# A change to a kernel

A Trainium2 kernel in Tile. Each change is traced through the code before it is run; then its result is given, and at the end why.

## The inputs

From the reference program:

~~~python
D_MODEL = 1024
BATCH = 1
SEQ = 256
DEPTH = 1
DEC_BATCH = 1
DEC_SEQ = 1024
PAST_LEN = 128
HEAD_DIM = 64
A_HEADS = 8
A_KV_HEADS = 2
A_WINDOW = 128
B_GROUPS = ((128, 1), (512, 4), (2048, 16))
B_HEADS_PER_GROUP = 4
B_HEADS = B_HEADS_PER_GROUP * len(B_GROUPS)
N_BIAS_HEADS = A_HEADS + B_HEADS
REL_BUCKETS = 32
REL_MAX_DISTANCE = 1024
D_FF = 4 * D_MODEL
A_Q = A_HEADS * HEAD_DIM
A_KV = A_KV_HEADS * HEAD_DIM
B_W = B_HEADS * HEAD_DIM
B_OUT = B_HEADS_PER_GROUP * HEAD_DIM
IN_COLS = A_Q + 2 * A_KV + 3 * B_W + 2 * D_MODEL
RMS_EPS = 1e-6
NEG_INF = -1e30
kernel_name = 'hybrid_gated_window_dilated_encoder'
_drawn_inputs = setup_inputs
def setup_inputs(seed: int = 0) -> dict:
    key = jax.random.key(seed)
    ks = jax.random.split(key, 14)
    def nrm(k, shape, scale):
        return scale * jax.random.normal(k, shape, jnp.float32)
    return {
        'x_prompt': nrm(ks[0], (BATCH, SEQ, D_MODEL), 1.0),
        'x_sample': nrm(ks[1], (DEC_BATCH, DEC_SEQ, D_MODEL), 1.0),
        'rel_bias': nrm(ks[2], (REL_BUCKETS, N_BIAS_HEADS), 0.5),
        'g_mix': 1.0 + nrm(ks[3], (DEPTH, D_MODEL), 0.05),
        'w_in': nrm(ks[4], (DEPTH, D_MODEL, IN_COLS), D_MODEL ** -0.5),
        'b_gate': nrm(ks[5], (DEPTH, 2 * D_MODEL), 0.1),
        'w_branch_a': nrm(ks[6], (DEPTH, A_Q, D_MODEL), A_Q ** -0.5),
        'w_branch_b': nrm(ks[7], (DEPTH, B_OUT, D_MODEL), B_OUT ** -0.5),
        'w_out': nrm(ks[8], (DEPTH, D_MODEL, D_MODEL), D_MODEL ** -0.5),
        'attn_sink': nrm(ks[9], (DEPTH, A_HEADS), 0.5),
        'g_mlp': 1.0 + nrm(ks[10], (DEPTH, D_MODEL), 0.05),
        'w_up': nrm(ks[11], (DEPTH, D_MODEL, D_FF), D_MODEL ** -0.5),
        'w_down': nrm(ks[12], (DEPTH, D_FF, D_MODEL), D_FF ** -0.5),
        'g_final': 1.0 + nrm(ks[13], (D_MODEL,), 0.05),
    }
def setup_inputs(seed=0):
    import zlib
    import numpy as np
    out = dict(_drawn_inputs(seed))
    spreads = {}
    factors = {'g_mix': 6.058, 'b_gate': 8.0, 'attn_sink': 8.0, 'g_mlp': 4.64}
    for name, (base, spread) in spreads.items():
        noise = np.random.default_rng([zlib.crc32(name.encode()), seed]).standard_normal(out[name].shape)
        drawn = base * np.exp(spread * noise) if base else spread * noise
        out[name] = __import__('jax').numpy.asarray(drawn.astype(out[name].dtype))
    for name, factor in factors.items():
        out[name] = (out[name] * factor).astype(out[name].dtype)
    return out
~~~

## The kernel

This version passes the check below. Parts that the changes do not touch are left out, as marked.

~~~python
from contextlib import ExitStack
import numpy as np
import concourse.bass as bass
import concourse.tile as tile
from concourse import mybir
from concourse._compat import with_exitstack
from concourse.masks import make_identity
F32 = mybir.dt.float32
F32R = mybir.dt.float32r
AF = mybir.ActivationFunctionType
ALU = mybir.AluOpType
P = 128
D = 1024
KC = D // P
NS, NP = 1024, 256
T = NS + NP
NT = T // P
BLOCKS = ((0, 512), (512, 512), (1024, 256))
HD = 64
AH = 8
BH = 4
FF = 4 * D
EPS = 1e-6
NEG = -1e30
BUCKETS, MAXD = 32, 1024
LINE = 512
ZERO = 255
ROW = 2 * HD + 4
OFF_Q, OFF_K, OFF_V, OFF_G = 768, 1536, 2304, 3072
N_M, N_Q, N_W = 33, 8, 10
# ... lines 31 to 36 stand in the diff
    exact = half // 2
    rel = np.arange(LINE) - ZERO
    hot = np.zeros((BUCKETS + 1, len(LINES), LINE), np.float32)
    for i, (step, window, same, _, _) in enumerate(LINES):
        r = rel * step
# ... lines 42 to 44 left out
        b = np.where((np.abs(rel) <= window) & (rel % same == 0), b, BUCKETS)
# ... lines 46 to 48 left out
    tiles = []
# ... lines 50 to 70 left out
):
# ... lines 72 to 82 left out
    const = ctx.enter_context(tc.tile_pool(name="const", bufs=1))
    dram = ctx.enter_context(tc.tile_pool(name="dram", bufs=1, space=bass.MemoryType.DRAM))
    small = ctx.enter_context(tc.tile_pool(name="small", bufs=4))
    slots = ctx.enter_context(tc.tile_pool(name="slots", bufs=N_M))
    psum = ctx.enter_context(tc.tile_pool(name="psum", bufs=1, space=PSUM))
    def slot(name, shape=(P, D), dt=F32):
        return slots.tile(list(shape), dt, name=name, tag="m", bufs=N_M)
    def wslot(name, shape=(P, D), dt=F32):
        return slots.tile(list(shape), dt, name=name, tag="w", bufs=N_W)
    def bank(tag, name=None):
        return psum.tile([P, 512], F32, name=name or tag, tag=tag, bufs={"mm": 3, "sc": 2, "pt": 2, "pv": 1}[tag])
    class Chunk:
        def __init__(self, name, dt=F32, main=slot):
            self.s = main(name, (P, NS), dt)
            self.p = slots.tile([P, NP], dt, name=name + "p", tag="q", bufs=N_Q)
        def __getitem__(self, i):
            rows, cols = i
# ... lines 100 to 105 stand in the diff
            self.spec = (name, k, dt, make)
            for b in blocks:
                self.block(b)
        def block(self, b):
            name, k, dt, make = self.spec
            n = BLOCKS[b][1]
            per = min(k, 4 * 256 // n)
            for i in range(k // per):
                self.t[b, i] = make(f"{name}_{b}_{i}", (P, per, n), dt)
        def at(self, k, t0, n, nk=1):
            b = min(t0 // 512, 2)
            per = self.t[b, 0].shape[1]
            o = t0 - BLOCKS[b][0]
            a = self.t[b, k // per][:, k % per : k % per + nk, o : o + n]
# ... lines 120 to 128 stand in the diff
            nc.tensor.matmul(ps, a, b, start=i == 0, stop=i == len(seq) - 1)
            if i % 8 == 7:
                yield
    def run(gen):
        for _ in gen:
            pass
    specs, ready = [], []
    def spec_cols(src, c):
        specs.append((src[:, :, c : c + P], (P, KC, P), wslot))
# ... lines 138 to 141 left out
        spec_cols(w_in3, P * c)
    for g in range(3):
        for hp in range(2):
            for off in (OFF_K, OFF_V, OFF_Q):
# ... lines 146 to 152 stand in the diff
        if c % 4 == 0:
            specs.append((w_b3[:, :, P * c : P * c + 4 * P], (P, 2, 4 * P), wslot))
        spec_cols(w_in3, OFF_G + D + P * c)
    n_out = len(specs)
    for h in range(2):
        for i in range(4):
            specs.append((w_out3[:, 2 * i : 2 * i + 2, 512 * h : 512 * h + 512], (P, 2, 512), wslot))
    G = 2
# ... lines 161 to 166 left out
    order += [("d", f) for f in range(G * NG - G, G * NG)]
    for kind, f in order:
        if kind == "u":
            spec_cols(w_up3, P * f)
# ... lines 171 to 182 stand in the diff
        taken[0] += 1
        while len(ready) < min(len(specs), i + 1 + (AHEAD if ahead is None else ahead)):
            prepare()
        return ready[i]
    ident = const.tile([P, P], F32, name="ident")
    make_identity(nc, ident)
    eps = const.tile([P, 1], F32, name="eps")
    nc.vector.memset(eps, EPS)
# ... lines 191 to 196 stand in the diff
        sd = small.tile([P, 1], F32, name="sd")
        nc.scalar.activation(sd, ss, AF.Sqrt, bias=eps, scale=1.0 / D)
        rs = small.tile([P, 1], F32, name="rs")
        nc.vector.reciprocal(rs, sd)
        return rs
    def norm(src, g, make):
        xn = make("xn", (P, D))
        rs = rms(src, xn)
        nc.vector.scalar_tensor_tensor(xn, src, rs, g, op0=ALU.mult, op1=ALU.mult)
        return xn
    def turn(xn, hi, lo, t):
        per = hi.per(P * t)
        for h in range(2):
            ps = bank("pt", "tr")
            for i in range(4):
                k = 4 * h + i
                nc.tensor.transpose(ps[:, P * i : P * (i + 1)], xn[:, P * k : P * (k + 1)], ident)
            p3 = ps.rearrange("p (i q) -> p i q", i=4)
            for i in range(0, 4, per):
                split(hi.at(4 * h + i, P * t, P, per), lo.at(4 * h + i, P * t, P, per), p3[:, i : i + per, :])
    flip = [0]
    def copy(out, in_, scale=None):
        flip[0] ^= 1
        if flip[0]:
            nc.scalar.activation(out, in_, AF.Copy, scale=1.0 if scale is None else scale)
        elif scale is None:
            nc.vector.tensor_copy(out, in_)
# ... lines 224 to 230 stand in the diff
        a = lines[i][:, :, :]
        n = LINES[i][4]
        return bass.AP(a.tensor, a.offset + LINE * lo + ZERO + first, [[n * LINE - 1, P], [LINE, 2], [1, cols]])
    def make_line(i):
        h0, n = LINES[i][3:]
        hs = wslot("hs", (BUCKETS + 1, LINE))
        nc.gpsimd.dma_start(hs, hot[:, i, :])
        ps = bank("sc", "line")
        nc.tensor.matmul(ps[:NH, :], tab, hs, start=True, stop=True)
        ln = wslot("ln", (NH, LINE))
        nc.vector.tensor_copy(ln[:NH, :], ps[:NH, :])
        d = dram.tile([n, LINE], F32, name=f"line{i}")
        nc.gpsimd.dma_start(d, ln[h0 : h0 + n, :])
        wide = dram.tile([P, n, LINE], F32, name=f"wide{i}")
# ... lines 245 to 270 stand in the diff
                h_hi.block(t // 4)
                h_lo.block(t // 4)
            xn = norm(xs[t], gm, slot)
# ... lines 274 to 298 stand in the diff
    nc.vector.tensor_scalar(nsink, nsink, -1.0, None, op0=ALU.mult)
# ... lines 300 to 320 stand in the diff
                ps = bank("pt")
                for i in range(n):
                    nc.tensor.transpose(ps[:, P * i : P * i + P], vt[:, P * (t + i) : P * (t + i + 1)], ident)
                dst = st["v"][0][:, t : t + 4, :] if t < 8 else st["v"][1]
                copy(dst, ps[:, : P * n].rearrange("p (i q) -> p i q", i=n))
                yield
        def v_at(st, t):
            return st["v"][0][:, t, :] if t < 8 else st["v"][1][:, t - 8, :]
# ... lines 329 to 370 stand in the diff
            out = []
            for t in range(NT):
                s0, n = (0, 8) if t < 8 else (8, 2)
                lo, hi = max(t - 1, s0), min(t + 1, s0 + n - 1)
                out.append(([(0, P, P * t, P * lo)], P * (hi - lo + 1), P * (lo - t + 1)))
            return out
        def load_bias(u):
            b = a3("bias", bufs=2)
# ... lines 379 to 381 left out
            g, hp = (u - 4) // 2, (u - 4) % 2
# ... lines 383 to 390 left out
        def rows_out(g, n, gi):
            step = STEPS[g][gi >= NS]
            base, length = (0, NS) if gi < NS else (NS, NP)
            r, j = divmod(gi - base, length // step)
            first = base + r + step * j
            return slice(first, first + step * (n - 1) + 1, step)
        def attend(u, st, bias, flat):
            g, hp = (u - 4) // 2, (u - 4) % 2
            tiles = tiles_of(u)
            live = {}
            def scores(t):
# ... lines 402 to 419 stand in the diff
                    )
                if u < 4:
                    nc.vector.scalar_tensor_tensor(
                        nm, m, -1.0, nsink[:, 2 * u : 2 * u + 2], op0=ALU.mult, op1=ALU.min
                    )
                else:
                    nc.vector.tensor_scalar(nm, m, -1.0, None, op0=ALU.mult)
                for h in range(2):
# ... lines 428 to 459 stand in the diff
                                pv[p0 : p0 + n, HD * h : HD * h + HD],
                                pt[:, 2 * b + h, p0 : p0 + n],
# ... lines 462 to 478 stand in the diff
                    scores(i)
                    yield
                if 0 <= i - 1 < n:
                    transposes(i - 1)
                    yield
# ... lines 484 to 495 stand in the diff
        first_units()
        run(project_unit(0, st))
        bias = load_bias(0)
# ... lines 499 to 504 stand in the diff
                nbias = load_bias(u + 1)
                together(attend(u, st, *bias), project_unit(u + 1, nxt))
            else:
                for _ in attend(u, st, *bias):
                    next(ga)
            st, bias = nxt, nbias
    with ExitStack() as pre:
        late = pre.enter_context(tc.tile_pool(name="late", bufs=2))
        def lslot(name, shape=(P, D), dt=F32, tag="l4"):
            return late.tile(list(shape), dt, name=name, tag=tag, bufs={"l4": 3, "r": 2, "sg": 3}[tag])
        def maker(*makes):
            it = iter(makes)
            return lambda *args: next(it)(*args)
        o_hi = Wide("ohi", 4, F32R, (), make=maker(slot, slot, slot, wslot, slot))
        o_lo = Wide("olo", 4, F32R, (), make=maker(lslot, lslot, lslot, wslot, lslot))
        def fetch_a(b):
            t0, n = BLOCKS[b]
# ... lines 522 to 601 stand in the diff
                                       for k in range(2)])
            sg = sg[:, :n]
            nc.vector.tensor_tensor(sg, ps[:, :n], sg, op=ALU.mult)
            m = mT.at(c, t0, n)
            nc.vector.tensor_tensor(m, m, sg, op=ALU.add)
        def branch_b():
            for c in range(KC):
# ... lines 609 to 620 stand in the diff
            while pending:
                yield from product(*pending.pop(0))
        def steps(main, side, every=1):
# ... lines 624 to 650 stand in the diff
    h_hi, h_lo = Wide("h2hi", KC, F32R, ()), Wide("h2lo", KC, F32R, ())
    with ExitStack() as pre:
        late = pre.enter_context(tc.tile_pool(name="late", bufs=4))
        def lslot(name, shape=(P, D), dt=F32):
            return late.tile(list(shape), dt, name=name, tag="l4", bufs=6)
        for i in (4, 5, 6):
            specs[n_out + i] = specs[n_out + i][:2] + (lslot,)
        gm = slot("gm2")
        nc.sync.dma_start(gm, g_mlp[0].partition_broadcast(P))
        xn = {}
        for hh in range(2):
            sl = slice(512 * hh, 512 * hh + 512)
            ws = [weight(0) for _ in range(4)]
            parts = {}
            def part(t):
                make = wslot if hh else slot
                mhi, mlo = make("mhi", (P, KC, P), F32R), make("mlo", (P, KC, P), F32R)
                per = mT.per(P * t)
# ... lines 669 to 672 left out
            for t in range(NT):
# ... lines 674 to 681 left out
                if hh == 1 and t:
                    if t in (1, 5, 9):
                        h_hi.block(t // 4)
                        h_lo.block(t // 4)
                    turn(xn.pop(t - 1), h_hi, h_lo, t - 1)
                nc.vector.tensor_tensor(x2[t][:, sl], x2[t][:, sl], ps, op=ALU.add)
                if hh == 1:
                    xn[t] = norm(x2[t], gm, wslot)
    with ExitStack() as pre:
# ... lines 691 to 702 stand in the diff
                nc.scalar.activation(r, ps[:, :n], AF.Relu)
                nc.scalar.activation(uh, r, AF.Square)
                nc.gpsimd.tensor_tensor(u, r, r, op=ALU.mult)
                nc.vector.tensor_tensor(ul, u, uh.bitcast(F32), op=ALU.subtract)
            run(project(evac, w, blocks))
# ... lines 708 to 719 stand in the diff
            if kind == "u":
                up(f)
                i += 1
                continue
            i += G
            ws = [weight() for _ in range(G)]
            last = f == FF // P - G
            if last:
                gf = wslot("gf")
                nc.sync.dma_start(gf, g_final.partition_broadcast(P))
            for t in range(NT):
# ... lines 731 to 738 left out
                if last:
                    y = wslot("y")
                    rs = rms(x2[t], y)
# ... lines 742 to 746 left out
def kernel(**inputs):
# ... lines 748 to 751 left out
    for name, a in [(n, inputs[n]) for n in _INS] + [("hot", _constants())]:
        a = np.ascontiguousarray(a)
        arrays[f"in_{name}_dram"] = a
        args.append(nc.dram_tensor(f"in_{name}_dram", a.shape, mybir.dt.from_np(a.dtype), kind="ExternalInput").ap())
    for i, (shape, dtype) in enumerate(_OUTS):
        dt = mybir.dt.from_np(np.dtype(dtype))
        args.append(nc.dram_tensor(f"out_{i}_dram", shape, dt, kind="ExternalOutput").ap())
# ... lines 759 to 762 left out
~~~

## The check

Each version is built for the chip and then run in the instruction-level simulator with its race detector on. The run must end, and the outputs must be finite and agree with the reference within bounds. A version can fail by a data race, a semaphore race, a deadlock, NaN or inf, wrong values, a read of memory that it has not written, or a refusal by the build. The simulator fills memory that was never written with NaN and refuses most reads of bytes that still belong to an earlier tile. Tile gives a tile its slot at its first write; tiles of one tag take their slots in the order in which the code first writes them, while other ready work may be reordered; a deadlock over slots is found when the kernel is built. The race detector takes semaphore waits and drains, with what follows from them, as order. Queue order serves between TensorE's matmuls and transposes, except in the row-tile case below; on another engine it does not order a compute instruction's write after an earlier compute instruction's read, whatever the distance. It also counts as data races, when nothing orders them, two engines on one PSUM bank and 32-partition quadrant, reads included; two matmuls from different row tiles of one tiling mode into one bank and quadrant; and two Pool instructions in which different Q7 cores both read or both write the same 16 partitions, the cores being counted from each operand's start partition. A wait on an engine's compute instruction covers its earlier compute instructions. Most reads of SBUF or PSUM bytes last written under another tensor's name are refused, padding included.

## Change 1, to the kernel above

~~~diff
--- before.py
+++ after.py
@@ -31,6 +31,7 @@
 AHEAD = 1
 LINES = ((1, 128, 1, 0, AH), (1, 64, 1, AH, BH), (4, 64, 1, AH + BH, BH), (2, 128, 2, AH + BH, BH),
          (8, 128, 2, AH + 2 * BH, BH), (2, 512, 8, AH + 2 * BH, BH))
+HALVES = (slice(0, HD), slice(HD, P))
 STEPS = ((1, 1), (4, 2), (8, 2))
 def _constants():
     half = BUCKETS // 2
@@ -100,6 +101,9 @@
             if cols.start >= NS:
                 return self.p[rows, cols.start - NS : cols.stop - NS]
             return self.s[rows, cols]
+    class Pair(Chunk):
+        def __init__(self, s, p):
+            self.s, self.p = s, p
     class Wide:
         def __init__(self, name, k, dt, blocks=(0, 1, 2), make=slot):
             self.t = {}
@@ -120,9 +124,9 @@
             return a[:, 0, :] if nk == 1 else a
         def per(self, t0):
             return self.t[min(t0 // 512, 2), 0].shape[1]
-    def split(hi, lo, src):
+    def split(hi, lo, src, low=None):
         nc.scalar.activation(hi, src, AF.Copy)
-        nc.vector.tensor_tensor(lo, src, hi.bitcast(F32), op=ALU.subtract)
+        (low or nc.vector).tensor_tensor(lo, src, hi.bitcast(F32), op=ALU.subtract)
     def mm3(ps, pairs):
         seq = [x for (lh, ll), (rh, rl) in pairs for x in ((ll, rh), (lh, rl), (lh, rh))]
         for i, (a, b) in enumerate(seq):
@@ -146,7 +150,7 @@
                 spec_cols(w_in3, off + 256 * g + P * hp)
     for c in range(KC):
         spec_cols(w_in3, OFF_G + P * c)
-    for b in range(len(BLOCKS)):
+    for _ in range(2):
         for c in range(0, KC, 2):
             specs.append((w_a3[:, :, P * c : P * c + 2 * P], (P, 4, 2 * P), wslot))
     for c in range(KC):
@@ -171,12 +175,18 @@
         else:
             specs.append((w_down[0, P * f : P * f + P, :], (P, D), wslot))
     taken = [0]
-    def prepare():
-        src, shape, make = specs[len(ready)]
-        raw = wslot("raw", shape)
-        nc.sync.dma_start(raw, src)
+    raws = []
+    def fetch():
+        src, shape, _ = specs[len(raws)]
+        raws.append(wslot("raw", shape))
+        nc.sync.dma_start(raws[-1], src)
+    def prepare(low=None):
+        i = len(ready)
+        while len(raws) <= i:
+            fetch()
+        _, shape, make = specs[i]
         hi, lo = make("whi", shape, F32R), make("wlo", shape, F32R)
-        split(hi, lo, raw)
+        split(hi, lo, raws[i], low)
         ready.append((hi, lo))
     def weight(ahead=None):
         i = taken[0]
@@ -191,6 +201,8 @@
     bg = const.tile([P, 2 * KC], F32, name="bg")
     nsink = const.tile([P, AH], F32, name="nsink")
     tab = const.tile([BUCKETS + 1, AH + 3 * BH], F32, name="tab")
+    nm_a = const.tile([P, AH, NT], F32, name="nm_a")
+    l_a = const.tile([P, AH, NT], F32, name="l_a")
     def rms(src, junk):
         ss = small.tile([P, 1], F32, name="ss")
         nc.scalar.activation(junk, src, AF.Square, accum_out=ss)
@@ -224,7 +236,8 @@
         else:
             nc.vector.tensor_scalar(out, in_, scale, None, op0=ALU.mult)
     NH = AH + 3 * BH
-    scr_a = dram.tile([T, AH * HD], F32, name="scr_a")
+    scr_a = dram.tile([AH * HD, T], F32, name="scr_a")
+    scr_l = dram.tile([AH, T], F32, name="scr_l")
     scr_b = dram.tile([T, 3, 2, ROW], F32, name="scr_b")
     lines = []
     def toeplitz(i, cols, first, lo):
@@ -245,26 +258,24 @@
         nc.gpsimd.dma_start(wide, d[:, :].unsqueeze(0).to_broadcast([P, n, LINE]))
         lines.append(wide)
     h_hi, h_lo = Wide("hhi", KC, F32R, ()), Wide("hlo", KC, F32R, ())
-    ones = wslot("ones", (1, P))
-    nc.vector.memset(ones, 1.0)
-    grow = wslot("grow", (1, D))
-    nc.scalar.dma_start(grow, g_mix)
-    nc.scalar.dma_start(tab[:BUCKETS, :], rel_bias)
-    nc.vector.memset(tab[BUCKETS:, :], NEG)
     xs = {}
     def load_x(ts):
         for t in ts:
             xs[t] = slot("xt")
             nc.sync.dma_start(xs[t], x_rows(t))
-    load_x(range(0, 4))
-    prepare()
-    prepare()
+    gm = slot("gm")
+    load_x((0,))
+    nc.sync.dma_start(gm, g_mix[0].partition_broadcast(P))
+    load_x((1,))
+    fetch()
+    load_x((2, 3))
+    for _ in range(3):
+        fetch()
     load_x(range(4, 8))
-    gm = slot("gm")
-    for h in range(2):
-        ps = bank("mm", "gmp")
-        nc.tensor.matmul(ps, ones, grow[:, 512 * h : 512 * h + 512], start=True, stop=True)
-        nc.vector.tensor_copy(gm[:, 512 * h : 512 * h + 512], ps)
+    nc.scalar.dma_start(tab[:BUCKETS, :], rel_bias)
+    nc.vector.memset(tab[BUCKETS:, :], NEG)
+    warm = small.tile([P, 1], F32, name="sd")
+    nc.scalar.activation(warm, eps, AF.Sqrt)
     def enter(ts):
         for t in ts:
             if t in (0, 4, 8):
@@ -274,25 +285,23 @@
             yield
             turn(xn, h_hi, h_lo, t)
             yield
-    def project(evac, w=None, blocks=(0, 1, 2)):
+    def project(evac, w=None, blocks=BLOCKS):
         hi, lo = w or weight()
-        for b in blocks:
-            t0, n = BLOCKS[b]
+        for t0, n in blocks:
             ps = bank("mm")
             yield from mm3(
                 ps[:, :n],
                 [((hi[:, k, :], lo[:, k, :]), (h_hi.at(k, t0, n), h_lo.at(k, t0, n))) for k in range(KC)],
             )
-            evac(b, ps)
+            evac(t0, n, ps)
     def together(*gens):
         gens = list(gens)
         while gens:
             for g in list(gens):
                 if next(g, gens) is gens:
                     gens.remove(g)
-    run(enter(range(4)))
-    prepare()
-    prepare()
+    run(enter(range(2)))
+    prepare(nc.gpsimd)
     load_x(range(8, 10))
     nc.scalar.dma_start(bg, b_gate[0].rearrange("(k p) -> p k", p=P))
     nc.scalar.dma_start(nsink, sink[0].partition_broadcast(P))
@@ -300,21 +309,32 @@
     mT = Wide("mT", KC, F32, ())
     with ExitStack() as pre:
         att = pre.enter_context(tc.tile_pool(name="att", bufs=3))
-        def a3(name, shape=(P, 2, 3 * P), bufs=3):
-            return att.tile(list(shape), F32, name=name, tag=name, bufs=bufs)
-        def permuted(dst, ps, b, g):
-            t0, n = BLOCKS[b]
-            step = STEPS[g][b == 2]
-            d = dst.p if b == 2 else dst.s
-            j0 = (t0 - (NS if b == 2 else 0)) // step
+        def a3(name, shape=(P, 2, 3 * P), bufs=3, dt=F32):
+            return att.tile(list(shape), dt, name=name, tag=name, bufs=bufs)
+        def permuted(dst, ps, t0, n, g):
+            step = STEPS[g][t0 >= NS]
+            d = dst.p if t0 >= NS else dst.s
+            j0 = t0 % NS // step
             d = d.rearrange("p (r j) -> p r j", r=step)[:, :, j0 : j0 + n // step]
             return d, ps[:, :n].rearrange("p (j r) -> p r j", r=step)
         def into(dst, g, scale=None):
-            return lambda b, ps: copy(*permuted(dst, ps, b, g), scale)
-        def values(st, g, vt=None):
-            if vt is None:
-                vt = Chunk("vt")
-                yield from project(into(vt, g))
+            return lambda t0, n, ps: copy(*permuted(dst, ps, t0, n, g), scale)
+        def queries():
+            return [Chunk("q", F32R) for _ in range(2)]
+        def into_parts(dst):
+            def evac(t0, n, ps):
+                cols = slice(t0, t0 + n)
+                for h in range(2):
+                    r, o = HALVES[h], HALVES[1 - h]
+                    nc.scalar.activation(dst[h][r, cols], ps[r, :n], AF.Copy, scale=0.125)
+                    nc.vector.scalar_tensor_tensor(
+                        dst[h][o, cols], ps[r, :n], 0.125, dst[h][r, cols].bitcast(F32),
+                        op0=ALU.mult, op1=ALU.subtract,
+                    )
+            return evac
+        def values(st, g):
+            vt = Chunk("vt")
+            yield from project(into(vt, g))
             st["v"] = (slot("v", (P, 8, P)), slots.tile([P, 2, P], F32, name="vp", tag="q", bufs=N_Q))
             for t in range(0, NT, 4):
                 n = min(4, NT - t)
@@ -329,42 +349,54 @@
         shared = {}
         def project_unit(u, st):
             if u < 4:
-                st["k"], st["v"], g = shared["k"][u // 2], shared["v"], 0
-                if u < 2:
-                    st["q"] = shared["q"][u]
-                    return
-            else:
-                g = (u - 4) // 2
-                st["k"] = Chunk("k")
-                yield from project(into(st["k"], g))
-                yield from values(st, g)
+                st["k"], st["v"] = shared["k"][u // 2], shared["v"]
+                if u == 0:
+                    st["q"] = shared["q"]
+                else:
+                    st["q"] = queries()
+                    yield from project(into_parts(st["q"]))
+                return
+            g = (u - 4) // 2
+            st["k"] = Chunk("k")
+            yield from project(into(st["k"], g))
+            yield from values(st, g)
             st["q"] = Chunk("q")
             yield from project(into(st["q"], g, 0.125))
         def first_units():
-            kk = [Chunk(f"kk{i}") for i in range(2)]
+            kp = slot("kp", (P, 4, NP), F32R)
+            kk = [Pair(slot("kk", (P, NS), F32R), kp[:, i, :]) for i in range(4)]
             vt = Chunk("vt")
-            qs = [Chunk("q") for _ in range(2)]
-            shared["k"], shared["q"] = kk, qs
-            def keys(b, ps):
-                t0, n = BLOCKS[b]
+            shared["k"], shared["q"] = (kk[:2], kk[2:]), queries()
+            def keys(t0, n, ps):
                 for i in range(2):
-                    r = slice(HD * i, HD * i + HD)
-                    copy(kk[i][r, t0 : t0 + n], ps[r, :n])
-            jobs = [(weight(0), e) for e in (keys, into(vt, 0), into(qs[0], 0, 0.125), into(qs[1], 0, 0.125))]
-            coming = [enter(range(4, 8)), enter(range(8, 10)), iter(())]
-            for b in range(3):
-                for i, (w, evac) in enumerate(jobs):
-                    for _ in project(evac, w, (b,)):
-                        if b or i:
-                            next(coming[b], None)
+                    r, o = HALVES[i], HALVES[1 - i]
+                    (hi, lo), cols = shared["k"][i], slice(t0, t0 + n)
+                    split(hi[r, cols], lo[r, cols], ps[r, :n])
+                    nc.scalar.activation(hi[o, cols], ps[r, :n], AF.Copy)
+                    nc.vector.tensor_tensor(lo[o, cols], ps[r, :n], hi[r, cols].bitcast(F32), op=ALU.subtract)
+            evacs = (keys, into(vt, 0), into_parts(shared["q"]))
+            ws = []
+            coming = [enter(range(2, 4)), enter(range(4, 8)), enter(range(8, 10)), iter(())]
+            for b, (t0, n) in enumerate(((0, 256), (256, 256), (512, 512), (1024, 256))):
+                for i, evac in enumerate(evacs):
+                    if b == 0:
+                        ws.append(weight(0))
+                        if i < 2:
+                            prepare(nc.gpsimd)
+                    for _ in project(evac, ws[i], ((t0, n),)):
+                        next(coming[b], None)
                 run(coming[b])
-                if b == 0:
+                if b == 1:
                     make_line(0)
-            for i in range(2):
-                r, o = slice(HD * i, HD * i + HD), slice(HD * (1 - i), HD * (1 - i) + HD)
-                for c in (kk[i].s, kk[i].p):
-                    nc.sync.dma_start(c[o, :], c[r, :])
-            run(values(shared, 0, vt))
+            shared["v"] = [slot("va", (P, 4 if t < 8 else 2, 2, 2, HD), F32R) for t in range(0, NT, 4)]
+            for t in range(0, NT, 4):
+                n = min(4, NT - t)
+                ps = bank("pt")
+                for i in range(n):
+                    nc.tensor.transpose(ps[:, P * i : P * i + P], vt[:, P * (t + i) : P * (t + i + 1)], ident)
+                v = shared["v"][t // 4]
+                split(v[:, :, :, 0, :], v[:, :, :, 1, :],
+                      ps[:, : P * n].rearrange("p (i g d) -> p i g d", i=n, g=2))
         def tiles_of(u):
             if u >= 4:
                 return _group_tiles((u - 4) // 2)
@@ -402,18 +434,26 @@
                 pieces, W, c0 = tiles[t]
                 if c0 is None:
                     c0 = flat[t >= 8]
-                s = a3("s")
+                s = a3("s", bufs=4)
                 m = small.tile([P, 2], F32, name="m", tag="m")
                 o = a3("o", (P, ROW))
-                nm, l = o[:, 2 * HD : 2 * HD + 2], o[:, 2 * HD + 2 :]
+                if u < 4:
+                    nm, l = nm_a[:, 2 * u : 2 * u + 2, t], l_a[:, 2 * u : 2 * u + 2, t]
+                else:
+                    nm, l = o[:, 2 * HD : 2 * HD + 2], o[:, 2 * HD + 2 :]
                 for h in range(2):
                     ps = bank("sc")
                     rows = slice(HD * h, HD * h + HD)
                     for p0, n, qa, ka in pieces:
-                        nc.tensor.matmul(
-                            ps[p0 : p0 + n, :W], st["q"][rows, qa : qa + n], st["k"][rows, ka : ka + W],
-                            start=True, stop=True,
-                        )
+                        if u < 4:
+                            q = st["q"][h][:, qa : qa + n]
+                            nc.tensor.matmul(ps[:, :W], q, st["k"][1][:, ka : ka + W], start=True, stop=False)
+                            nc.tensor.matmul(ps[:, :W], q, st["k"][0][:, ka : ka + W], start=False, stop=True)
+                        else:
+                            nc.tensor.matmul(
+                                ps[p0 : p0 + n, :W], st["q"][rows, qa : qa + n], st["k"][rows, ka : ka + W],
+                                start=True, stop=True,
+                            )
                     nc.vector.tensor_tensor_reduce(
                         s[:, h, :W], ps[:, :W], bias[:, h, c0 : c0 + W], 1.0, -3.0e38,
                         op0=ALU.add, op1=ALU.max, accum_out=m[:, h : h + 1],
@@ -428,32 +468,48 @@
                     nc.scalar.activation(
                         s[:, h, :W], s[:, h, :W], AF.Exp, bias=nm[:, h : h + 1], accum_out=l[:, h : h + 1]
                     )
-                if u < 4:
-                    es = small.tile([P, 2], F32, name="es", tag="es")
-                    nc.vector.tensor_tensor(es, nm, nsink[:, 2 * u : 2 * u + 2], op=ALU.subtract)
-                    nc.scalar.activation(es, es, AF.Exp)
-                    nc.vector.tensor_tensor(l, l, es, op=ALU.add)
-                    nc.vector.reciprocal(l, l)
-                live[t] = (s, o, l)
+                live[t] = (s, o)
             def transposes(t):
                 W = tiles[t][1]
-                s, o, l = live[t]
-                pt = a3("pt", (P, 6, P))
+                s, o = live[t]
+                pt = a3("pt", (P, 6, P), bufs=2, dt=F32R if u < 4 else F32)
+                low = s.rearrange("p h (b q) -> p (h b) q", q=P).bitcast(F32R)
                 jobs = [(b, h) for b in range(W // P) for h in range(2)]
-                for i in range(0, len(jobs), 4):
-                    ps = bank("pt")
-                    part = jobs[i : i + 4]
-                    for j, (b, h) in enumerate(part):
-                        nc.tensor.transpose(ps[:, P * j : P * j + P], s[:, h, P * b : P * b + P], ident)
-                    copy(pt[:, i : i + len(part), :], ps[:, : P * len(part)].rearrange("p (i q) -> p i q", i=len(part)))
-                live[t] = (pt, o, l)
+                banks = []
+                for i, (b, h) in enumerate(jobs):
+                    if i % 4 == 0:
+                        banks.append((i, min(len(jobs), i + 4), bank("pt")))
+                    ps = banks[-1][2]
+                    nc.tensor.transpose(ps[:, P * (i % 4) : P * (i % 4) + P], s[:, h, P * b : P * b + P], ident)
+                for i, e, ps in banks:
+                    dst, src = pt[:, i:e, :], ps[:, : P * (e - i)].rearrange("p (i q) -> p i q", q=P)
+                    if u < 4:
+                        split(dst, low[:, i:e, :], src)
+                    else:
+                        copy(dst, src)
+                live[t] = (pt, low, o)
             def values_of(t):
                 pieces, W, _ = tiles[t]
-                pt, o, l = live.pop(t)
+                pt, low, o = live.pop(t)
                 nb = W // P
                 pv = bank("pv")
+                if u < 4:
+                    for b in range(nb):
+                        k = pieces[0][3] // P + b
+                        v = st["v"][k // 4][:, k % 4, u // 2].rearrange("p a d -> p (a d)")
+                        for p in (low, pt):
+                            nc.tensor.matmul(
+                                pv[:, : 2 * P], v, p[:, 2 * b : 2 * b + 2, :].rearrange("p h q -> p (h q)"),
+                                start=b == 0 and p is low, stop=b == nb - 1 and p is pt,
+                            )
+                    for h in range(2):
+                        r, q = HALVES[h], slice(P * h, P * h + P)
+                        nc.scalar.activation(o[r, :P], pv[HALVES[1], q], AF.Copy)
+                        nc.vector.tensor_tensor(o[r, :P], pv[HALVES[0], q], o[r, :P], op=ALU.add)
+                    nc.gpsimd.dma_start(scr_a[P * u : P * u + P, P * t : P * t + P], o[:, :P])
+                    return
                 for h in range(2):
-                    vc = slice(HD * (u // 2), HD * (u // 2) + HD) if u < 4 else slice(HD * h, HD * h + HD)
+                    vc = HALVES[h]
                     for p0, n, qa, ka in pieces:
                         for b in range(nb):
                             nc.tensor.matmul(
@@ -462,17 +518,9 @@
                                 v_at(st, ka // P + b)[:, vc],
                                 start=b == 0, stop=b == nb - 1,
                             )
-                if u < 4:
-                    nc.vector.tensor_tensor(
-                        o[:, : 2 * HD].rearrange("p (h d) -> p h d", h=2),
-                        pv[:, : 2 * HD].rearrange("p (h d) -> p h d", h=2),
-                        l.unsqueeze(2).to_broadcast([P, 2, HD]), op=ALU.mult,
-                    )
-                    nc.gpsimd.dma_start(scr_a[P * t : P * t + P, P * u : P * u + P], o[:, : 2 * HD])
-                else:
-                    copy(o[:, : 2 * HD], pv[:, : 2 * HD])
-                    for p0, n, qa, ka in pieces:
-                        nc.gpsimd.dma_start(scr_b[rows_out(g, n, qa), g, hp, :], o[p0 : p0 + n, :])
+                copy(o[:, : 2 * HD], pv[:, : 2 * HD])
+                for p0, n, qa, ka in pieces:
+                    nc.gpsimd.dma_start(scr_b[rows_out(g, n, qa), g, hp, :], o[p0 : p0 + n, :])
             n = len(tiles)
             for i in range(n + 2):
                 if i < n:
@@ -484,12 +532,22 @@
                 if 0 <= i - 2 < n:
                     values_of(i - 2)
                     yield
+        def sums_a():
+            sinks = nsink.unsqueeze(2).to_broadcast([P, AH, NT])
+            nc.vector.tensor_tensor(nm_a, nm_a, sinks, op=ALU.subtract)
+            nc.scalar.activation(nm_a, nm_a, AF.Exp)
+            nc.vector.tensor_tensor(l_a, l_a, nm_a, op=ALU.add)
+            nc.vector.reciprocal(l_a, l_a)
+            ps = bank("pt")
+            nc.tensor.transpose(ps[: AH * NT, :P], l_a.rearrange("p h t -> p (h t)"), ident)
+            rows_l = wslot("rows", (AH * NT, P))
+            nc.vector.tensor_copy(rows_l, ps[: AH * NT, :P])
+            nc.gpsimd.dma_start(scr_l[:, :].rearrange("h (t q) -> (h t) q", q=P), rows_l)
         def gates_a():
             for b in range(3):
                 mT.block(b)
             for c in range(KC):
-                def evac(b, ps, c=c):
-                    t0, n = BLOCKS[b]
+                def evac(t0, n, ps, c=c):
                     nc.scalar.activation(mT.at(c, t0, n), ps[:, :n], AF.Sigmoid, bias=bg[:, c : c + 1])
                 yield from project(evac)
         st = {}
@@ -499,6 +557,8 @@
         ga = gates_a()
         for u in range(10):
             nxt, nbias = {}, None
+            if u == 4:
+                sums_a()
             if u in (1, 3, 4, 5, 6):
                 make_line(len(lines))
             if u < 9:
@@ -522,80 +582,82 @@
             o_hi.block(b)
             o_lo.block(b)
             per = o_hi.per(t0)
-            oas = {}
-            first, last = t0 // P, (t0 + n) // P
-            for t in range(first, last + 1):
-                if t < last:
-                    oas[t] = lslot("oa", (P, AH * HD), tag="r")
-                    nc.gpsimd.dma_start(oas[t], scr_a[P * t : P * t + P, :])
-                    yield
-                if t > first:
-                    oa = oas.pop(t - 1)
-                    ps = bank("pt")
-                    for i in range(4):
-                        nc.tensor.transpose(ps[:, P * i : P * i + P], oa[:, P * i : P * i + P], ident)
-                    p3 = ps.rearrange("p (i q) -> p i q", i=4)
-                    for i in range(0, 4, per):
-                        split(o_hi.at(i, P * (t - 1), P, per), o_lo.at(i, P * (t - 1), P, per), p3[:, i : i + per, :])
-                    yield
-        def branch_a(b):
-            t0, n = BLOCKS[b]
+            scr = scr_a[:, t0 : t0 + n].rearrange("(k p) n -> p k n", p=P)
+            oas, ls = {}, {}
+            for i in range(0, 4, per):
+                oas[i] = wslot("oa", (P, per, n))
+                nc.gpsimd.dma_start(oas[i], scr[:, i : i + per, :])
+                ls[i] = wslot("ls", (P, per, n))
+                for h in range(2):
+                    a = scr_l[:, :]
+                    src = bass.AP(a.tensor, a.offset + (2 * i + h) * T + t0, [[0, HD], [2 * T, per], [1, n]])
+                    nc.gpsimd.dma_start(ls[i][HALVES[h]], src)
+            yield
+            for i in range(0, 4, per):
+                nc.vector.tensor_tensor(oas[i], oas[i], ls[i], op=ALU.mult)
+                split(o_hi.at(i, t0, n, per), o_lo.at(i, t0, n, per), oas[i])
+                yield
+        def branch_a(*blocks):
             for c in range(KC):
                 if c % 2 == 0:
                     hi, lo = weight()
                 cols = slice(P * (c % 2), P * (c % 2) + P)
-                ps = bank("mm")
-                yield from mm3(ps[:, :n], [((hi[:, k, cols], lo[:, k, cols]), (o_hi.at(k, t0, n), o_lo.at(k, t0, n)))
-                                           for k in range(4)])
-                m = mT.at(c, t0, n)
-                nc.vector.tensor_tensor(m, ps[:, :n], m, op=ALU.mult)
-        def merge_groups(ob_hi, ob_lo):
-            rs, os = {}, {}
-            for i in range(NT + 2):
+                for t0, n in blocks:
+                    ps = bank("mm")
+                    yield from mm3(ps[:, :n], [((hi[:, k, cols], lo[:, k, cols]), (o_hi.at(k, t0, n), o_lo.at(k, t0, n)))
+                                               for k in range(4)])
+                    m = mT.at(c, t0, n)
+                    nc.vector.tensor_tensor(m, ps[:, :n], m, op=ALU.mult)
+        merged = {}
+        def merge_groups():
+            rs = {}
+            for i in range(NT + 1):
                 if i < NT:
                     rs[i] = lslot("r", (P, 3, 2, ROW), tag="r")
-                    nc.gpsimd.dma_start(rs[i], scr_b[P * i : P * i + P, :, :, :])
+                    nc.sync.dma_start(rs[i], scr_b[P * i : P * i + P, :, :, :])
                     yield
-                if 0 < i <= NT:
+                if i:
                     r = rs.pop(i - 1)
                     nm, ls = r[:, :, :, 2 * HD : 2 * HD + 2], r[:, :, :, 2 * HD + 2 :]
                     mm = small.tile([P, 2, 2], F32, name="mm_", tag="m")
                     nc.vector.tensor_tensor(mm, nm[:, 0], nm[:, 1], op=ALU.min)
                     nc.vector.tensor_tensor(mm, mm, nm[:, 2], op=ALU.min)
-                    e = small.tile([P, 3, 2, 2], F32, name="e", tag="e")
+                    e = small.tile([P, 3, 2, 2], F32, name="e", tag="e", bufs=2)
                     nc.vector.tensor_tensor(e, mm.unsqueeze(1).to_broadcast([P, 3, 2, 2]), nm, op=ALU.subtract)
                     nc.scalar.activation(e, e, AF.Exp)
-                    z = small.tile([P, 3, 2, 2], F32, name="z", tag="z")
+                    z = small.tile([P, 3, 2, 2], F32, name="z", tag="z", bufs=2)
                     nc.vector.tensor_tensor(z, e, ls, op=ALU.mult)
                     nc.vector.tensor_tensor(z[:, 0], z[:, 0], z[:, 1], op=ALU.add)
                     nc.vector.tensor_tensor(z[:, 0], z[:, 0], z[:, 2], op=ALU.add)
                     nc.vector.reciprocal(z[:, 0], z[:, 0])
                     nc.vector.tensor_tensor(e, e, z[:, 0].unsqueeze(1).to_broadcast([P, 3, 2, 2]), op=ALU.mult)
-                    o = os[i - 1] = wslot("ox", (P, 3, 2, 2, HD))
+                    yield
+                    o = [r[:, g, :, : 2 * HD].rearrange("p a (h d) -> p a h d", h=2) for g in range(3)]
                     for g in range(3):
                         nc.vector.tensor_tensor(
-                            o[:, g], r[:, g, :, : 2 * HD].rearrange("p a (h d) -> p a h d", h=2),
-                            e[:, g].unsqueeze(3).to_broadcast([P, 2, 2, HD]), op=ALU.mult,
+                            o[g], o[g], e[:, g].unsqueeze(3).to_broadcast([P, 2, 2, HD]), op=ALU.mult
                         )
-                    nc.gpsimd.tensor_tensor(o[:, 0], o[:, 0], o[:, 1], op=ALU.add)
-                    nc.gpsimd.tensor_tensor(o[:, 0], o[:, 0], o[:, 2], op=ALU.add)
+                    m = slots.tile([P, 2, 2, HD], F32, name="merged", tag="q", bufs=N_Q) if i <= N_Q else lslot(
+                        "merged", (P, 2, 2, HD), tag="sg")
+                    nc.vector.tensor_tensor(m, o[0], o[1], op=ALU.add)
+                    nc.vector.tensor_tensor(m, m, o[2], op=ALU.add)
+                    merged[i - 1] = m.rearrange("p a h d -> p (a h d)")
                     yield
-                if i > 1:
-                    t = i - 2
-                    if t in (0, 4, 8):
-                        ob_hi.block(t // 4)
-                        ob_lo.block(t // 4)
-                    o = os.pop(t)[:, 0].rearrange("p a h d -> p (a h d)")
-                    ps = bank("pt")
-                    for j in range(2):
-                        nc.tensor.transpose(ps[:, P * j : P * j + P], o[:, P * j : P * j + P], ident)
-                    split(ob_hi.at(0, P * t, P, 2), ob_lo.at(0, P * t, P, 2),
-                          ps[:, : 2 * P].rearrange("p (i q) -> p i q", i=2))
-                    yield
+        def turn_merged(ob_hi, ob_lo):
+            for t in range(NT):
+                if t in (0, 4, 8):
+                    ob_hi.block(t // 4)
+                    ob_lo.block(t // 4)
+                o = merged.pop(t)
+                ps = bank("pt")
+                for j in range(2):
+                    nc.tensor.transpose(ps[:, P * j : P * j + P], o[:, P * j : P * j + P], ident)
+                split(ob_hi.at(0, P * t, P, 2), ob_lo.at(0, P * t, P, 2),
+                      ps[:, : 2 * P].rearrange("p (i q) -> p i q", i=2))
+                yield
         pending = []
-        def product(b, c, w, sg):
+        def product(t0, n, c, w, sg):
             hi, lo = w
-            t0, n = BLOCKS[b]
             cols = slice(P * (c % 4), P * (c % 4) + P)
             ps = bank("mm")
             yield from mm3(ps[:, :n], [((hi[:, k, cols], lo[:, k, cols]), (ob_hi.at(k, t0, n), ob_lo.at(k, t0, n)))
@@ -609,12 +671,11 @@
                 if c % 4 == 0:
                     wb = weight()
                 w = weight()
-                for b in range(3):
-                    def evac(b, ps, c=c, wb=wb):
-                        n = BLOCKS[b][1]
+                for b in BLOCKS:
+                    def evac(t0, n, ps, c=c, wb=wb):
                         sg = lslot("sg", (P, 512), tag="sg")
                         nc.scalar.activation(sg[:, :n], ps[:, :n], AF.Sigmoid, bias=bg[:, KC + c : KC + c + 1])
-                        pending.append((b, c, wb, sg))
+                        pending.append((t0, n, c, wb, sg))
                     yield from project(evac, w, (b,))
                     if len(pending) > 2:
                         yield from product(*pending.pop(0))
@@ -624,27 +685,19 @@
             for i, _ in enumerate(main):
                 if i % every == 0:
                     next(side, None)
-        fa = fetch_a(0)
-        steps(ga, fa)
-        run(fa)
-        fa = fetch_a(1)
-        steps(branch_a(0), fa)
-        run(fa)
-        fa = fetch_a(2)
-        ob_hi = Wide("obhi", 2, F32R, (), make=wslot)
-        ob_lo = Wide("oblo", 2, F32R, (), make=lslot)
-        mg = merge_groups(ob_hi, ob_lo)
         def then(*gens):
             for g in gens:
                 yield from g
-        side = then(fa, mg)
-        steps(branch_a(1), side)
-        steps(branch_a(2), side)
-        bb = branch_b()
-        for i, _ in enumerate(side):
-            if i % 3 == 0:
-                next(bb)
-        run(bb)
+        ob_hi = Wide("obhi", 2, F32R, (), make=wslot)
+        ob_lo = Wide("oblo", 2, F32R, (), make=lslot)
+        side = then(fetch_a(0), merge_groups())
+        steps(ga, side)
+        run(side)
+        side = then(fetch_a(1), fetch_a(2), turn_merged(ob_hi, ob_lo))
+        steps(branch_a(BLOCKS[0]), side)
+        steps(branch_a(*BLOCKS[1:]), side)
+        run(side)
+        run(branch_b())
     x2 = [slot(f"x2_{t}") for t in range(NT)]
     for t in range(NT):
         nc.sync.dma_start(x2[t], x_rows(t))
@@ -691,12 +744,11 @@
         late = pre.enter_context(tc.tile_pool(name="late", bufs=4))
         def lslot(name, shape=(P, D), dt=F32):
             return late.tile(list(shape), dt, name=name, tag="l4", bufs=4)
-        def up(f, w=None, blocks=(0, 1, 2)):
+        def up(f, w=None, blocks=BLOCKS):
             if f not in us:
                 us[f] = Chunk("uhi", F32R), Chunk("ulo", F32R, main=lslot)
             hi, lo = us[f]
-            def evac(b, ps):
-                t0, n = BLOCKS[b]
+            def evac(t0, n, ps):
                 r = late.tile([P, 512], F32, name="r", tag="r", bufs=2)[:, :n]
                 u = late.tile([P, 512], F32, name="u", tag="u", bufs=2)[:, :n]
                 uh, ul = hi[:, t0 : t0 + n], lo[:, t0 : t0 + n]
@@ -708,12 +760,11 @@
         us = {}
         acc = [0]
         w0, w1 = weight(), weight()
-        for w, f, b in ((w0, 0, 0), (w0, 0, 1), (w1, 1, 0), (w1, 1, 1)):
-            up(f, w, (b,))
-            if f == 0 and b == 0:
-                turn(xn.pop(NT - 1), h_hi, h_lo, NT - 1)
-        up(0, w0, (2,))
-        up(1, w1, (2,))
+        up(0, w0, BLOCKS[:2])
+        turn(xn.pop(NT - 1), h_hi, h_lo, NT - 1)
+        up(1, w1, BLOCKS[:2])
+        up(0, w0, BLOCKS[2:])
+        up(1, w1, BLOCKS[2:])
         i = 2
         while i < len(order):
             kind, f = order[i]
~~~

### Trace

1. The hunks in order.
 - `HALVES` and `Pair`: slices (0,64) and (64,128), and a wrapper over two existing tiles.
 - `split(..., low)`, `fetch`, `raws`, `prepare(low)`: tag "w", and the subtraction may go to GpSimd.
 - Specs: the `w_a3` lists go from three passes to two, so 8 entries.
 - `nm_a`, `l_a`, `scr_a` (transposed), `scr_l`: 640 B more of const, plus DRAM.
 - Start-up: `gm` by broadcast DMA, `warm`, and a new load order.
 - `project` takes (t0, n) blocks. `queries`, `into_parts` and `first_units` write F32R q, k and v in hi/lo parts.
 - `attend`: F32R scores, `low` written over `s`, "s" 4 bufs, "pt" 2 bufs, and `pv` transposed for u < 4.
 - `sums_a`: one "pt" bank and one "w" tile.
 - `fetch_a`, `branch_a`, `merge_groups`, `turn_merged`, `steps`: tags "w", "l4", "q", "sg", "r", bank "pt".
 - `up`: the block argument, and the turn of the last tile now comes after blocks 0 and 1 of f=0.

2. Specs. `for _ in range(2)` over c = 0, 2, 4, 6 gives 8 entries. `branch_a` is called twice and takes a weight at each even c, so 8 are taken. At start-up, `prepare(nc.gpsimd)` makes index 0, and two more calls after `weight(0)` make indices 1 and 2. Four `fetch` calls filled `raws` 0..3 before that, so index 3 is found later by `weight()`. The GpSimd subtraction reads `raw` and `hi`, both in SBUF. This closes.

3. Score algebra for u < 4. `dst[h][r]` holds q hi and `dst[h][o]` holds q lo, while `hi[r]` and `hi[o]` both hold k hi. One K=128 matmul on k lo and one on k hi sum all four products. The DVE input pairs in `into_parts` are PSUM rows r and SBUF rows r, with one SBUF input each. The first matmul has start=True and covers all W columns. This closes.

4. `low` is a view of `s`. Does it overwrite blocks still to be transposed? All 4 or 6 transposes are written before `for i, e, ps in banks`, so each split comes after every read of `s` in the code, and Tile orders that write-after-read. Six jobs use two "pt" banks, which is the tag's capacity. With W=256, low[:, 0:4] is written in full and only blocks 0..3 are read. This closes.

5. `pv` for u < 4. The output is [128, 256], with rows 0..63 from v hi and rows 64..127 from v lo. ACT copies the lower half to `o[r]` and DVE adds the upper half, with one input in PSUM and one in SBUF. `scr_a` rows P*u + 64h + d match the k-chunk layout read by `fetch_a`. `scr_l` row h, column t*128+q matches `(h t) q`, and offset (2i+h)*T with step 2T selects head 2k+h. `nm_a` and `l_a` are written for 8 heads by 10 tiles before `sums_a` at u == 4. Values close.

6. `merge_groups`. `merged` takes tag "q" for i = 1..8 (1 KiB, equal to NP floats) and "sg" for the last two, and "sg" has 3. Later "sg" tiles in `branch_b` come after `turn_merged`. No shortage shows there.

7. Tag "l4", with bufs 3 in this phase. `o_lo` is made by `maker(lslot, lslot, lslot, wslot, lslot)`. For n=512 per is 2, giving two tiles; for n=256 per is 4, giving one. So "l4" carries olo0_0, olo0_1, olo1_0, olo2_0, then oblo0, oblo1, oblo2 (`ob_lo` has k=2, one tile per block). Who frees each? olo0_* are freed by the last matmul of `branch_a(BLOCKS[0])`. olo1_0 and olo2_0 are freed by the c=7 matmuls of `branch_a(*BLOCKS[1:])`. The oblo tiles are freed only in `branch_b`.

8. First run, side steps by hand. `mm3` has 4*3 = 12 matmuls and yields once, at i = 7. `branch_a(BLOCKS[0])` therefore gives 8 steps:
 - steps 1–3 are `fetch_a(1)`;
 - step 4 is the DMAs of `fetch_a(2)` and step 5 its split;
 - steps 6, 7, 8 are `turn_merged` t = 0, 1, 2.

 Does olo2_0, written in code at c=4, block c=5..7? It waits for olo0_* to be released. The c=6 weights were prepared at c=4, before that step. In "w" then: ohi1_1, olo1_1, oa and ls of block 2 (4 tiles), the c=4 pair (2), and raw plus the c=6 pair (3). That is 9 of 10 once the c=2 pair is gone. The matmuls go on, olo0_* are released, and olo2_0 and oblo0 take their slots. The first run closes.

9. Second run. `branch_a(*BLOCKS[1:])` yields twice per c:
 - c=0: t=3 and t=4
 - c=1: t=5 and t=6
 - c=2: t=7 and t=8
 - c=3: t=9 and the end of the side.

 At t=4, `ob_lo.block(1)` makes oblo1, first written by that step's split. "l4" then holds olo1_0, olo2_0 and oblo0, all three slots. oblo1 can get its slot only after the c=7 matmuls of this run, since oblo0 lives into `branch_b`.

10. Can those c=7 matmuls be reached? The scheduler may run other ready work, so oblo1's wait does not itself stop TensorE. The lo subtraction at t=4 reads `ps`, so t=4 holds one "pt" bank and t=5 the other (bufs 2). Transposes at t=6 have no bank, and t=7 and t=8 queue behind in tag order. ob_hi block 2, a `wslot`, is first written by the split at t=8, so it cannot be written either.

11. Do the weights that c=6 and c=7 need stand behind obhi2 in tag "w"? `weight()` with AHEAD = 1 prepares exactly one ahead: c=2 prepares the c=4 pair, and c=4 prepares the c=6 pair. t=8 is emitted in the second half of c=2, before `weight()` at c=4. So raw, whi and wlo for c=6 come after obhi2 in the tag's order, and tiles of one tag are first written in code order. Their writes wait for obhi2 even if a slot is free. No earlier surplus helps, since step 2 leaves `ready` at most one ahead.

12. The cycle: oblo1 waits for olo1_0 or olo2_0 to be released; that waits for the c=7 matmuls; those wait for the c=6 weights; those wait for obhi2's first write; that waits for the t=8 transposes and a "pt" bank; the bank waits for the t=4 subtraction into oblo1. In the earlier code the merge took about three steps per tile inside the side generator, so t=4 was emitted only after the 16 `branch_a` steps, and this wait did not arise.

13. Remaining places. "s" +1 and "pt" −1 cancel at 3 KiB per partition each, and the const growth is small. `up` keeps its coverage: blocks 0 and 1 for f=0, the turn of the last tile, then f=1, then block 2. The turn comes before any read of h2 block 2.

14. Weighing. The values and operand forms close. The slot cycle in step 12 depends only on code order and fixed tag sizes, so it holds on every schedule, and it is met while the kernel is built, before anything runs. The forecast is a deadlock over slots among "l4", "pt" and "w" in the second `branch_a` run.

Verdict before the run: it deadlocks (chance of passing: 7 in 100).

### Result

The version deadlocked.

~~~text
DeadlockException: Deadlock detected!
Tile x2_1_8063 (needed by I-8073, InstDMACopy from kernel.py::703) is waiting for a slot of tag 'm' of pool 'slots' (bufs=33); all of that tag's slots are held by hhi_0_0_114, hhi_0_1_115, hhi_0_2_116, hhi_0_3_117, hhi_1_0_356, hhi_1_1_357, hhi_1_2_358, hhi_1_3_359, hhi_2_0_566, hhi_2_1_567, hlo_0_0_118, hlo_0_1_119, hlo_0_2_120, hlo_0_3_121, hlo_1_0_360, hlo_1_1_361, hlo_1_2_362, hlo_1_3_363, hlo_2_0_568, hlo_2_1_569, mT_0_0_5553, mT_0_1_5554, mT_0_2_5555, mT_0_3_5556, mT_1_0_5557, mT_1_1_5558, mT_1_2_5559, mT_1_3_5560, mT_2_0_5561, mT_2_1_5562, ohi_1_0_6682, ohi_2_0_6750, x2_0_8062.
Tile oblo_1_0_6885 (needed by I-6890, InstTensorTensor from kernel.py::129) is waiting for a slot of tag 'l4' of pool 'late' (bufs=3); all of that tag's slots are held by oblo_0_0_6795, olo_1_0_6684, olo_2_0_6751.
Tile pt_6924 (needed by I-6925, InstMatmult from kernel.py::654) is waiting for a slot of tag 'pt' (without tag= or offset=, a tile's tag is its name) of pool 'psum' (bufs=2); all of that tag's slots are held by pt_6886, pt_6905.
If the tiles on a line above must be live at the same time, raise bufs= for their tag or give some of them another tag.
  line 810, in kernel: with tile.TileContext(nc) as tc:
~~~

## Trying a fix

Step 12 found this cycle. In the message, oblo_1_0 waits for 'l4' (bufs=3), held by oblo_0_0, olo_1_0 and olo_2_0; pt_6924 waits behind pt_6886 and pt_6905. x2_0 holds the one 'm' slot left spare; block 1 of `ob_lo` can take it.

~~~diff
--- before.py
+++ after.py
@@ -690,5 +690,5 @@
                 yield from g
         ob_hi = Wide("obhi", 2, F32R, (), make=wslot)
-        ob_lo = Wide("oblo", 2, F32R, (), make=lslot)
+        ob_lo = Wide("oblo", 2, F32R, (), make=maker(lslot, slot, lslot))
         side = then(fetch_a(0), merge_groups())
         steps(ga, side)
~~~

In 'm', 30 tiles of h and `mT`, ohi_1_0, ohi_2_0 and oblo_1_0 make 33, its capacity; the x2 tiles come later. The t=4 split then frees its bank and obhi2 is written. oblo_2_0 still waits for 'l4', but the c=6 weights no longer stand behind it, and t=8 and t=9 fit the two banks. 'w' peaks at exactly 10. Numerical or race faults hidden by the deadlock remain the larger risk. Chance of passing: 80 in 100.

The patched version was refused by the build.

~~~text
DOES NOT COMPILE: [INTERNAL_ERROR] [NCC_INLA001] Unhandled exception with message: === BIR verification failed ===
Reason: Instruction output is consumed by FP32r matmult I-931 but is not rounded to FP32r
Instruction: I-813
Opcode: ISA
Instruction Source: (ISA: I-813)Source Kernel "kernel:"File "kernel.py",line 457
Output index: 0
Argument AP:
Access Pattern: [[768,128],[1,256]]
Offset: 0
Memory Location: {s_807}@SB<0,209120>(128x3072)#Internal DebugInfo: <s_807||[128, 2, 384]>
[cut]
~~~

### A second try, on top of the first

The first fault is gone: the patched kernel passes slot allocation, and one that the deadlock hid now shows. The message, cut after its first entry, says that I-813 at line 457 writes unrounded output which FP32r matmul I-931 consumes. The access pattern [1,256] and location s_807, [128, 2, 384], fit `tensor_tensor_reduce` writing `s[:, h, :W]` in F32 with h=0, W=256. The change set `low` as `s.rearrange(...).bitcast(F32R)`, and `values_of` feeds it to a matmul beside the F32R `v`. The split rounds those bytes again, but the verifier evidently ties the earlier F32 writer of the same tensor to the matmul; the in-place `AF.Exp` is another. So `low` needs its own F32R tile. The other printed matmul operands in F32R are tiles declared so, with no F32 writer.

~~~diff
--- before.py
+++ after.py
@@ -435,5 +435,5 @@
                 if c0 is None:
                     c0 = flat[t >= 8]
-                s = a3("s", bufs=4)
+                s = a3("s", bufs=2)
                 m = small.tile([P, 2], F32, name="m", tag="m")
                 o = a3("o", (P, ROW))
@@ -474,5 +474,5 @@
                 s, o = live[t]
                 pt = a3("pt", (P, 6, P), bufs=2, dt=F32R if u < 4 else F32)
-                low = s.rearrange("p h (b q) -> p (h b) q", q=P).bitcast(F32R)
+                low = a3("low", (P, 6, P), bufs=2, dt=F32R) if u < 4 else None
                 jobs = [(b, h) for b in range(W // P) for h in range(2)]
                 banks = []
~~~

Only the split now writes `low`, through an F32R tile. `s` dies at its transposes, so two cover scores(i) and transposes(i-1); two of `pt` and of `low` cover transposes(i-1) and values_of(i-2). Six tiles of 3 KiB replace four plus two, so the pool does not grow. Each slot is freed by instructions written before its next claimant. What remains is another fault behind this refusal, in values or races. Chance of passing: 82 in 100.

The patched version passed the check.

The patched version passed in the simulator and was not run on a chip, so both faults are cured for the check. The last run fits the reading that the refusal was tied to the tensor, but no run tested two `s` tiles apart from the new `low`. The patch gives up reusing the bytes of `s` as `low`. It also cuts "s" from four tiles to two, so `scores` can run less far ahead in every unit.

## Why change 1 failed

First fault: a tag hands out its slots at first write, in code order, and a slot returns only after its tile's last use. Before the change, `turn_merged` did not exist. The merge turned each tile after about three side steps, so block 1 of `ob_lo` was first written only after the `branch_a` steps. The link through tag "w" follows from `AHEAD = 1`; no message prints a "w" line. That moving one tile to "m" ended the deadlock agrees with it.

Second fault: the build requires here, as the message puts it, that the instruction output which an FP32r matmul consumes be rounded to FP32r. As the refusal shows, a `bitcast` view does not separate a tile from its earlier F32 writers, even where the bytes are written again first. Before the change `s` fed only F32 transposes, and the F32 matmuls read the separate `pt`. A tile declared F32R, written only by the split, satisfies the rule.

On a chip. The build stops while the instructions are being ordered, so no program exists and nothing reaches a chip.

The trace in hindsight. The forecast of a deadlock was right. Steps 7 and 9 to 12 decided it. The recounts stand: 3 + 2 + 3 side steps in the first run, t=8 in the second half of c=2, and in the earlier code t=4 turned at side step 22, after the 16 `branch_a` steps. Step 4 ordered the overwrite of `s` rightly, but its "This closes" missed the operand form, and so did step 14 with "The values and operand forms close": the build refused `low` as a view of `s`. The patched version, with a separate `low`, passed, which bears out the values of steps 3 and 5.

To carry over. When a generator that first writes new tiles is interleaved earlier with a consumer, list for each shared tag who still holds slots at that step. Then check whether the consumer's remaining weights are first written, in code order, behind a tile that the stalled generator must write. For an FP32r matmul, check also every writer of the operand's tile, through any view of it, not just the last one.
